# Residual split of the expert-table blocks in `hidden_and_gates`: moved from the GpSimd queue to the Vector queue and spread through its other work

A Trainium2 kernel in raw Bass, reviewed for correctness before it was run.

## The reference

~~~python
import jax, jax.numpy as jnp
from jax import lax
import numpy as np
D_MODEL = 1024
BATCH = 1
SEQ = 128
DEPTH = 1
DEC_BATCH = 1
DEC_SEQ = 1024
PAST_LEN = 128
GRID_W = 64
CHUNK = 128
EPS = 1e-6
SSD_HEADS = 8
SSD_HEADDIM = 64
SSD_WIDTH = SSD_HEADS * SSD_HEADDIM
SSD_GROUPS = 2
SSD_STATE = 128
SSD_CONV = 5
XBC_DIM = SSD_WIDTH + 2 * SSD_GROUPS * SSD_STATE
RET_HEADS = 8
RET_KDIM = 64
RET_VDIM = 64
RET_QK_WIDTH = RET_HEADS * RET_KDIM
RET_V_WIDTH = RET_HEADS * RET_VDIM
ROPE_BASE = 10000.0
MIX_WIDTH = SSD_WIDTH + RET_V_WIDTH
PROJ_WIDTH = SSD_WIDTH + XBC_DIM + 2 * SSD_HEADS + 2 * RET_QK_WIDTH + 2 * RET_V_WIDTH
PEER_HEADS = 8
PEER_NKEYS = 128
PEER_EXPERTS = PEER_NKEYS * PEER_NKEYS
PEER_QDIM = 256
PEER_HALF = PEER_QDIM // 2
PEER_TOPK = 16
PEER_BLOCK = 128
kernel_name = 'hybrid_ssd_retention_peer_diffusion_step'
def rmsnorm(x, w):
    x32 = x.astype(jnp.float32)
    y = x32 * lax.rsqrt(jnp.mean(x32 * x32, axis=-1, keepdims=True) + EPS)
    return (y * w).astype(x.dtype)
def group_norm_heads(y, w, b):
    bsz, t, h, p = y.shape
    y32 = y.astype(jnp.float32)
    mu = jnp.mean(y32, axis=-1, keepdims=True)
    var = jnp.mean(jnp.square(y32 - mu), axis=-1, keepdims=True)
    yn = ((y32 - mu) * lax.rsqrt(var + EPS)).reshape(bsz, t, h * p)
    return (yn * w + b).astype(y.dtype)
def depthwise_conv_centred(x, w, bias):
    pad = SSD_CONV // 2
    y = lax.conv_general_dilated(x, w[:, None, :], window_strides=(1,), padding=[(pad, pad)],
                                 dimension_numbers=('NWC', 'WIO', 'NWC'),
                                 feature_group_count=x.shape[-1])
    return y + bias
def rope_2d(x):
    bsz, t, h, d = x.shape
    rows_n = t // GRID_W
    row = jnp.repeat(jnp.arange(rows_n), GRID_W)
    col = jnp.tile(jnp.arange(GRID_W), rows_n)
    half = d // 2
    nf = half // 2
    inv = ROPE_BASE ** (-jnp.arange(nf, dtype=jnp.float32) / nf)
    def rot(xp, pos):
        ang = pos.astype(jnp.float32)[:, None] * inv[None, :]
        cos = jnp.cos(ang)[None, :, None, :].astype(x.dtype)
        sin = jnp.sin(ang)[None, :, None, :].astype(x.dtype)
        x1, x2 = xp[..., :nf], xp[..., nf:]
        return jnp.concatenate([x1 * cos - x2 * sin, x1 * sin + x2 * cos], axis=-1)
    return jnp.concatenate([rot(x[..., :half], row), rot(x[..., half:], col)], axis=-1)
def chunk_scan(q, k, v, log_a, s0, include_diag):
    b, t, h, n = q.shape
    p = v.shape[-1]
    nc = t // CHUNK
    dt = v.dtype
    qc = q.reshape(b, nc, CHUNK, h, n)
    kc = k.reshape(b, nc, CHUNK, h, n)
    vc = v.reshape(b, nc, CHUNK, h, p)
    cum = jnp.cumsum(log_a.astype(jnp.float32).reshape(b, nc, CHUNK, h), axis=2)
    mask = jnp.tril(jnp.ones((CHUNK, CHUNK), dtype=bool), k=0 if include_diag else -1)
    seg = cum[:, :, :, None, :] - cum[:, :, None, :, :]
    decay = jnp.exp(jnp.where(mask[None, None, :, :, None], seg, -jnp.inf)).astype(dt)
    scores = jnp.einsum('bcihn,bcjhn->bcijh', qc, kc) * decay
    y_intra = jnp.einsum('bcijh,bcjhp->bcihp', scores, vc)
    w_end = jnp.exp(cum[:, :, -1:, :] - cum).astype(dt)
    chunk_states = jnp.einsum('bcjhp,bcjhn->bchpn', vc * w_end[..., None], kc)
    chunk_decay = jnp.exp(cum[:, :, -1, :]).astype(dt)
    def step(state, inp):
        st, dec = inp
        return dec[:, :, None, None] * state + st, state
    final, starts = lax.scan(step, s0.astype(dt),
                             (jnp.moveaxis(chunk_states, 1, 0), jnp.moveaxis(chunk_decay, 1, 0)))
    starts = jnp.moveaxis(starts, 0, 1)
    y_inter = jnp.einsum('bcihn,bchpn->bcihp', qc * jnp.exp(cum).astype(dt)[..., None], starts)
    return (y_intra + y_inter).reshape(b, t, h, p), final
def bidir_scan(q, k, v_f, v_b, la_f, la_b, s0_f, s0_b):
    y_f, s_f = chunk_scan(q, k, v_f, la_f, s0_f, True)
    fl = lambda a: jnp.flip(a, axis=1)
    y_b, s_b = chunk_scan(fl(q), fl(k), fl(v_b), fl(la_b), s0_b, False)
    return y_f + fl(y_b), s_f, s_b
def token_mixers(h, s0, latent, w_in, conv_w, conv_b, dt_bias_f, dt_bias_b, a_log_f, a_log_b,
                 d_skip, ssm_norm_w, ret_logit_f, ret_logit_b, ret_gn_w, ret_gn_b, w_out):
    b, t, _ = h.shape
    proj = h @ w_in
    bounds = np.cumsum([SSD_WIDTH, XBC_DIM, 2 * SSD_HEADS, RET_QK_WIDTH, RET_QK_WIDTH, RET_V_WIDTH]).tolist()
    z, xbc, dt_raw, rq, rk, rv, rg = jnp.split(proj, bounds, axis=-1)
    xbc = jax.nn.silu(depthwise_conv_centred(xbc, conv_w, conv_b))
    xs, bm, cm = jnp.split(xbc, [SSD_WIDTH, SSD_WIDTH + SSD_GROUPS * SSD_STATE], axis=-1)
    xs = xs.reshape(b, t, SSD_HEADS, SSD_HEADDIM)
    rep = SSD_HEADS // SSD_GROUPS
    bm = jnp.repeat(bm.reshape(b, t, SSD_GROUPS, SSD_STATE), rep, axis=2)
    cm = jnp.repeat(cm.reshape(b, t, SSD_GROUPS, SSD_STATE), rep, axis=2)
    dt_f = jax.nn.softplus(dt_raw[..., :SSD_HEADS] + dt_bias_f)
    dt_b = jax.nn.softplus(dt_raw[..., SSD_HEADS:] + dt_bias_b)
    y_ssd, ssd_f, ssd_b = bidir_scan(cm, bm, xs * dt_f[..., None], xs * dt_b[..., None],
                                     -dt_f * jnp.exp(a_log_f), -dt_b * jnp.exp(a_log_b), s0[0], s0[1])
    y_ssd = (y_ssd + d_skip[:, None] * xs).reshape(b, t, SSD_WIDTH)
    y_ssd = rmsnorm(y_ssd * jax.nn.silu(z), ssm_norm_w)
    q = rq.reshape(b, t, RET_HEADS, RET_KDIM)
    k = rk.reshape(b, t, RET_HEADS, RET_KDIM) * (RET_KDIM ** -0.5)
    v = rv.reshape(b, t, RET_HEADS, RET_VDIM)
    if latent:
        q = rope_2d(q)
        k = rope_2d(k)
    la_f = jnp.broadcast_to(jax.nn.log_sigmoid(ret_logit_f), (b, t, RET_HEADS))
    la_b = jnp.broadcast_to(jax.nn.log_sigmoid(ret_logit_b), (b, t, RET_HEADS))
    y_ret, ret_f, ret_b = bidir_scan(q, k, v, v, la_f, la_b, s0[2], s0[3])
    y_ret = group_norm_heads(y_ret, ret_gn_w, ret_gn_b) * jax.nn.silu(rg)
    out = jnp.concatenate([y_ssd, y_ret], axis=-1) @ w_out
    return out, (ssd_f, ssd_b, ret_f, ret_b)
def peer(h, wq, keys, u_tab, v_tab):
    b, t, d = h.shape
    q = (h @ wq).reshape(b, t, PEER_HEADS, 2, PEER_HALF)
    s = jnp.einsum('bthsd,hskd->bthsk', q, keys).astype(jnp.float32)
    s1, i1 = lax.top_k(s[..., 0, :], PEER_TOPK)
    s2, i2 = lax.top_k(s[..., 1, :], PEER_TOPK)
    cand = (s1[..., :, None] + s2[..., None, :]).reshape(b, t, PEER_HEADS, PEER_TOPK * PEER_TOPK)
    cand_idx = (i1[..., :, None] * PEER_NKEYS + i2[..., None, :]).reshape(b, t, PEER_HEADS, PEER_TOPK * PEER_TOPK)
    top, pos = lax.top_k(cand, PEER_TOPK)
    idx = jnp.take_along_axis(cand_idx, pos, axis=-1)
    g = jax.nn.softmax(top, axis=-1).astype(h.dtype)
    n_sel = PEER_HEADS * PEER_TOPK
    nb = (b * t) // PEER_BLOCK
    hb = h.reshape(nb, PEER_BLOCK, d)
    ib = idx.reshape(nb, PEER_BLOCK, n_sel)
    gb = g.reshape(nb, PEER_BLOCK, n_sel)
    def expert_block(args):
        hx, ix, gx = args
        act = jax.nn.gelu(jnp.einsum('tkd,td->tk', u_tab[ix], hx))
        return jnp.einsum('tk,tkd->td', gx * act, v_tab[ix])
    return lax.map(expert_block, (hb, ib, gb)).reshape(b, t, d)
def trunk_layer(x, mod, s0, latent, ln1_w, ln2_w, mix_w, peer_w):
    sh1, sc1, g1, sh2, sc2, g2 = jnp.split(mod, 6, axis=-1)
    h = rmsnorm(x, ln1_w) * (1 + sc1) + sh1
    mix, states = token_mixers(h, s0, latent, *mix_w)
    x = x + g1 * mix
    h = rmsnorm(x, ln2_w) * (1 + sc2) + sh2
    x = x + g2 * peer(h, *peer_w)
    return x, states
def setup_inputs(seed: int = 0) -> dict:
    key = jax.random.key(seed)
    ks = jax.random.split(key, 32)
    f32 = jnp.float32
    nrm = lambda k, shape, scale: jax.random.normal(k, shape, f32) * scale
    def dt_bias(k):
        dt = jnp.exp(jax.random.uniform(k, (DEPTH, SSD_HEADS), f32, np.log(1e-3), np.log(1e-1)))
        return dt + jnp.log(-jnp.expm1(-dt))
    hh = jnp.arange(RET_HEADS, dtype=f32)
    gamma = 1.0 - 2.0 ** (-5.0 - hh)
    base_logit = jnp.log(gamma) + (5.0 + hh) * np.float32(np.log(2.0))
    return {
        'x_prompt': nrm(ks[0], (BATCH, SEQ, D_MODEL), 1.0),
        'x_sample': nrm(ks[1], (DEC_BATCH, DEC_SEQ, D_MODEL), 1.0),
        'state_ssd_fwd': nrm(ks[2], (DEC_BATCH, DEPTH, SSD_HEADS, SSD_HEADDIM, SSD_STATE), 0.3),
        'state_ssd_bwd': nrm(ks[3], (DEC_BATCH, DEPTH, SSD_HEADS, SSD_HEADDIM, SSD_STATE), 0.3),
        'state_ret_fwd': nrm(ks[4], (DEC_BATCH, DEPTH, RET_HEADS, RET_VDIM, RET_KDIM), 0.3),
        'state_ret_bwd': nrm(ks[5], (DEC_BATCH, DEPTH, RET_HEADS, RET_VDIM, RET_KDIM), 0.3),
        'c': nrm(ks[6], (DEC_BATCH, D_MODEL), 1.0),
        'c_ctx': nrm(ks[7], (D_MODEL,), 1.0),
        'w_mod': nrm(ks[8], (DEPTH, D_MODEL, 6 * D_MODEL), 0.5 * D_MODEL ** -0.5),
        'b_mod': nrm(ks[9], (DEPTH, 6 * D_MODEL), 0.02),
        'ln1_w': 1.0 + nrm(ks[10], (DEPTH, D_MODEL), 0.05),
        'w_in': nrm(ks[11], (DEPTH, D_MODEL, PROJ_WIDTH), D_MODEL ** -0.5),
        'conv_w': nrm(ks[12], (DEPTH, SSD_CONV, XBC_DIM), SSD_CONV ** -0.5),
        'conv_b': nrm(ks[13], (DEPTH, XBC_DIM), 0.02),
        'dt_bias_f': dt_bias(ks[14]),
        'dt_bias_b': dt_bias(ks[15]),
        'a_log_f': jnp.log(jax.random.uniform(ks[16], (DEPTH, SSD_HEADS), f32, 1.0, 16.0)),
        'a_log_b': jnp.log(jax.random.uniform(ks[17], (DEPTH, SSD_HEADS), f32, 1.0, 16.0)),
        'd_skip': 1.0 + nrm(ks[18], (DEPTH, SSD_HEADS), 0.1),
        'ssm_norm_w': 1.0 + nrm(ks[19], (DEPTH, SSD_WIDTH), 0.05),
        'ret_logit_f': base_logit[None, :] + nrm(ks[20], (DEPTH, RET_HEADS), 0.1),
        'ret_logit_b': base_logit[None, :] + nrm(ks[21], (DEPTH, RET_HEADS), 0.1),
        'ret_gn_w': 1.0 + nrm(ks[22], (DEPTH, RET_V_WIDTH), 0.05),
        'ret_gn_b': nrm(ks[23], (DEPTH, RET_V_WIDTH), 0.02),
        'w_out': nrm(ks[24], (DEPTH, MIX_WIDTH, D_MODEL), MIX_WIDTH ** -0.5),
        'ln2_w': 1.0 + nrm(ks[25], (DEPTH, D_MODEL), 0.05),
        'peer_wq': nrm(ks[26], (DEPTH, D_MODEL, PEER_HEADS * PEER_QDIM), D_MODEL ** -0.5),
        'peer_keys': nrm(ks[27], (DEPTH, PEER_HEADS, 2, PEER_NKEYS, PEER_HALF), PEER_HALF ** -0.5),
        'peer_u': nrm(ks[28], (DEPTH, PEER_EXPERTS, D_MODEL), D_MODEL ** -0.5),
        'peer_v': nrm(ks[29], (DEPTH, PEER_EXPERTS, D_MODEL), 1.0),
        'lnf_w': 1.0 + nrm(ks[30], (D_MODEL,), 0.05),
    }
def reference(x_prompt, x_sample, state_ssd_fwd, state_ssd_bwd, state_ret_fwd, state_ret_bwd, c, c_ctx,
              w_mod, b_mod, ln1_w, w_in, conv_w, conv_b, dt_bias_f, dt_bias_b, a_log_f, a_log_b, d_skip,
              ssm_norm_w, ret_logit_f, ret_logit_b, ret_gn_w, ret_gn_b, w_out, ln2_w,
              peer_wq, peer_keys, peer_u, peer_v, lnf_w):
    ctx, lat = x_prompt, x_sample
    new_ssd_f, new_ssd_b, new_ret_f, new_ret_b = [], [], [], []
    for l in range(DEPTH):
        mix_w = (w_in[l], conv_w[l], conv_b[l], dt_bias_f[l], dt_bias_b[l], a_log_f[l], a_log_b[l],
                 d_skip[l], ssm_norm_w[l], ret_logit_f[l], ret_logit_b[l], ret_gn_w[l], ret_gn_b[l], w_out[l])
        peer_w = (peer_wq[l], peer_keys[l], peer_u[l], peer_v[l])
        mod_ctx = (jax.nn.silu(c_ctx) @ w_mod[l] + b_mod[l])[None, None, :]
        mod_lat = (jax.nn.silu(c) @ w_mod[l] + b_mod[l])[:, None, :]
        nb_ctx = ctx.shape[0]
        z_ssd = jnp.zeros((nb_ctx, SSD_HEADS, SSD_HEADDIM, SSD_STATE), ctx.dtype)
        z_ret = jnp.zeros((nb_ctx, RET_HEADS, RET_VDIM, RET_KDIM), ctx.dtype)
        ctx, st = trunk_layer(ctx, mod_ctx, (z_ssd, z_ssd, z_ret, z_ret), False, ln1_w[l], ln2_w[l], mix_w, peer_w)
        new_ssd_f.append(st[0])
        new_ssd_b.append(st[1])
        new_ret_f.append(st[2])
        new_ret_b.append(st[3])
        s0_lat = (state_ssd_fwd[:, l], state_ssd_bwd[:, l], state_ret_fwd[:, l], state_ret_bwd[:, l])
        lat, _ = trunk_layer(lat, mod_lat, s0_lat, True, ln1_w[l], ln2_w[l], mix_w, peer_w)
    y_prompt = rmsnorm(ctx, lnf_w)
    y_sample = rmsnorm(lat, lnf_w)
    return (y_prompt, y_sample, jnp.stack(new_ssd_f, axis=1), jnp.stack(new_ssd_b, axis=1),
            jnp.stack(new_ret_f, axis=1), jnp.stack(new_ret_b, axis=1))
_drawn_inputs = setup_inputs
def setup_inputs(seed=0):
    import zlib
    import numpy as np
    out = dict(_drawn_inputs(seed))
    spreads = {}
    factors = {'state_ssd_bwd': 3.298,
     'state_ret_fwd': 5.086,
     'state_ret_bwd': 5.045,
     'd_skip': 3.051,
     'ssm_norm_w': 3.1,
     'ret_gn_w': 3.753,
     'ret_gn_b': 17.505}
    for name, (base, spread) in spreads.items():
        noise = np.random.default_rng([zlib.crc32(name.encode()), seed]).standard_normal(out[name].shape)
        drawn = base * np.exp(spread * noise) if base else spread * noise
        out[name] = __import__('jax').numpy.asarray(drawn.astype(out[name].dtype))
    for name, factor in factors.items():
        out[name] = (out[name] * factor).astype(out[name].dtype)
    return out
~~~

## The kernel before

This version passed the check below.

Parts that the change does not touch are left out, as marked.

~~~python
from contextlib import ExitStack
import numpy as np
import concourse.bass as bass
from concourse import mybir
F32 = mybir.dt.float32
F32R = mybir.dt.float32r
U32 = mybir.dt.uint32
ALU = mybir.AluOpType
ACT = mybir.ActivationFunctionType
AXX = mybir.AxisListType.X
UPTO = 99
P = 128
D = 1024
KD = D // P
NT = 9
T = NT * P
GT = 2
DENSE = NT - GT
TE = DENSE * P
HEADS = 8
HD = 64
W_ = HEADS * HD
XBC = 1024
TAPS = 5
PROJ = 3600
REST0 = 512 + XBC + 16
TC = PROJ - XBC
EPS = 1e-6
NKEY = 128
TOPK = 16
NSEL = HEADS * TOPK
NEG = -1e30
LOW = -3.0e38
# ... lines 34 to 50 left out
def new_sem(nc, ctx, name, sems):
    sems.append(ctx.enter_context(nc.semaphore(name)))
# ... lines 53 to 65 left out
def modulation(nc, g):
    GW = 512
    NG = 2 * D // GW
    with ExitStack() as ctx:
        sb = lambda n, s, d=F32: ctx.enter_context(nc.sbuf_tensor(n, s, d))
# ... lines 71 to 133 left out
def norm_transpose(nc, g, v):
    with ExitStack() as ctx:
        sb = lambda n, s, d=F32: ctx.enter_context(nc.sbuf_tensor(n, s, d))
# ... lines 137 to 147 left out
        H = KD // 2
# ... lines 149 to 174 left out
        def _(dve):
# ... lines 176 to 187 left out
            def scale(t, s):
                dve.wait_ge(xn_free, t + 1)
                dve.tensor_scalar(xn[s][:], g.X[:, t, :], rs[:, bass.ds(t, 1)], None, ALU.mult).then_inc(xn_ready, 1)
            def evac(t, s, seq):
                dve.wait_ge(turned, t + 1)
# ... lines 193 to 221 left out
def twin(nc, ctx, name, shape):
    off = nc.sbuf_base
    assert off % 32 == 0
    whole = ctx.enter_context(nc.sbuf_tensor(name, shape, F32))
    return whole, nc.alloc_sbuf_tensor_at(name + "_rest", shape, F32R, offset=off)
def project_in(nc, g):
    PAD = TAPS // 2
    WID = T + 4 * PAD
    LAT = P + 2 * PAD
    TG = 384
    NB = XBC // P
    NQ = 3
    with ExitStack() as ctx:
        sb = lambda n, s, d=F32: ctx.enter_context(nc.sbuf_tensor(n, s, d))
# ... lines 236 to 428 left out
        def _(dve):
            dve.sem_inc(pre_free, 2)
            dve.sem_inc(acc_free, 2)
            def rest_x(n, s):
                dve.wait_ge(wx_hi_ready, n + 1)
                dve.tensor_tensor(wx_lo[s][:], wx[s][:], f(wx_hi[s][:]), ALU.subtract).then_inc(wx_lo_ready, 1)
            def rest_t(j):
                dve.wait_ge(wt_hi_ready, j + 1)
                dve.tensor_tensor(wt_lo[j % 2][:], wt[j % 2][:], f(wt_hi[j % 2][:]), ALU.subtract).then_inc(wt_lo_ready, 1)
            for q in range(T // TG):
                cols = slice(q * TG, (q + 1) * TG)
                dve.wait_ge(h_hi_ready, q + 1)
                dve.tensor_tensor(g.hT_lo[:, :, cols], g.hT[:, :, cols], f(h_hi[:, :, cols]), ALU.subtract).then_inc(h_lo_ready, 1)
                if q < 2:
                    rest_x(q, q)
            dve.wait_ge(small, 32)
            def conv(n, s):
                dve.wait_ge(pre_ready, n + 1)
                dve.wait_ge(acc_free, n + 1)
                N = WID - 2 * PAD
# ... lines 449 to 464 left out
            dve.wait_ge(wd_hi_ready, 1)
            dve.tensor_tensor(wd_lo[:], wd[:], f(wd_hi[:]), ALU.subtract).then_inc(wd_lo_ready, 1)
            rest_t(0)
            conv(NB - 2, 0)
# ... lines 469 to 487 left out
NR = NT + 1
RSC = HD ** -0.5
def decay_terms(nc, g):
    with ExitStack() as ctx:
        sb = lambda n, s, d=F32: ctx.enter_context(nc.sbuf_tensor(n, s, d))
# ... lines 493 to 593 left out
REC = W_ + 2 * P + 2 * W_
def backward_states(nc, g):
    with ExitStack() as ctx:
        sb = lambda n, s, d=F32: ctx.enter_context(nc.sbuf_tensor(n, s, d))
# ... lines 598 to 717 left out
def forward_scan(nc, g):
    with ExitStack() as ctx:
        sb = lambda n, s, d=F32: ctx.enter_context(nc.sbuf_tensor(n, s, d))
# ... lines 721 to 803 left out
        def _(act):
            def step(n, s, seq, b):
# ... lines 806 to 809 left out
                for q in range(4):
                    z = act.activation(qkT[:, 4 * q:4 * q + 4, :].rearrange("p h t -> p (h t)"), g.ps[q][0:HD, :], ACT.Copy)
                    z.then_inc(qkT_ready, 1)
                if not isinstance(n, int):
                    act.wait_ge(M_ready, n)
                for q in range(4):
# ... lines 816 to 820 left out
                    z.then_inc(dec_ready, 1)
                if not isinstance(n, int):
                    act.wait_ge(ycat_ready, n)
                act.activation(gate[:, 0, :], zvg[s][:, 0:W_], ACT.Silu)
                act.activation(gate[:, 1, :], zvg[s][:, 2 * W_:], ACT.Silu).then_inc(gates_ready, 1)
                if not isinstance(n, int):
                    turn(n - 1, 1 - s)
                act.wait_ge(ms_ready, n + 1)
# ... lines 829 to 839 left out
        def _(dve):
# ... lines 841 to 845 left out
            PRE = own.n
# ... lines 847 to 850 left out
            def step(n, s, seq, b):
# ... lines 852 to 867 left out
                dve.sem_inc(Mr_ready, 1)
                if not isinstance(n, int):
                    mix(n - 1, 1 - s)
                dve.wait_ge(ssd_done, n + 1)
# ... lines 872 to 890 left out
                link(dve.tensor_reduce(mean[:], h8(r[:]), AXX, ALU.add))
                link(dve.tensor_scalar(mean[:], mean[:], 1.0 / HD, None, ALU.mult))
                link(dve.tensor_tensor(h8(r[:]), h8(r[:]), heads_bcast(mean[:]), ALU.subtract))
                link(dve.tensor_tensor(r2[:], r[:], r[:], ALU.mult))
                link(dve.tensor_reduce(st[:, 1:9], h8(r2[:]), AXX, ALU.add))
                link(dve.tensor_scalar(st[:, 1:9], st[:, 1:9], 1.0 / HD, EPS, ALU.mult, ALU.add))
                dve.sem_inc(ms_ready, 1)
                dve.wait_ge(new_states, n + 1)
                if not isinstance(n, int):
                    dve.wait_ge(out_stored, 64)
                dve.tensor_tensor(h8(sf[:]), h8(sf[:]), row8(g.CD, n, 0).unsqueeze(2).broadcast_to([P, HEADS, HD]), ALU.mult)
# ... lines 902 to 925 left out
        def _(pe):
            pe.wait_ge(small, 7 * 16)
            def step(n, s, seq, b):
                first = isinstance(n, int)
                pe.wait_ge(loaded[s], (n // 2) * 80 + 80)
                if not first:
                    pe.wait_ge(state_ready, n)
                qk = W_ + 2 * P
# ... lines 934 to 946 left out
                pe.wait_ge(dec_ready, n * 4 + 1)
                if not first:
                    project(n - 1)
                if not first:
                    pe.wait_ge(out_stored, 64)
                pe.wait_ge(zeroed, 1)
# ... lines 953 to 957 left out
                pe.wait_ge(M_ready, n + 1)
                if not first:
                    pe.wait_ge(mixed, n + 2)
                for h in range(HEADS):
                    cols = slice(h * HD, (h + 1) * HD)
                    mm = pe.matmul(g.ps[6][:, cols], M[:, h, :], rec[s][:, cols], start=True, stop=True)
                mm.then_inc(ssd_done, 1)
                pe.wait_ge(weighed, n * 3 + 3)
                for h in range(HEADS):
                    pe.matmul(g.ps[(7, 0)[h // 4]][:, (h % 4) * P:(h % 4 + 1) * P], qkT[:, h, :],
                              sr[:, h].rearrange("p f d -> p (f d)"), start=True, stop=True)
                pe.wait_ge(Mr_ready, n + 1)
                for h in range(HEADS):
                    cols = slice(h * HD, (h + 1) * HD)
                    mm = pe.matmul(g.ps[4][:, cols], Mr[:, h, :], zvg[s][:, W_ + h * HD:W_ + (h + 1) * HD], start=True, stop=True)
                mm.then_inc(ret_done, 1)
                for gr in range(2):
                    cols = slice(gr * 256, (gr + 1) * 256)
                    pe.matmul(g.ps[1][:, cols], rec[s][:, W_ + gr * P:W_ + (gr + 1) * P], xw[:, cols], start=True, stop=True)
                for h in range(HEADS):
                    cols = slice(h * HD, (h + 1) * HD)
                    k = rec[s][:, qk + W_ + h * HD:qk + W_ + (h + 1) * HD]
                    mm = pe.matmul(g.ps[2][0:HD, cols], k, vw[:, cols], start=True, stop=True)
                mm.then_inc(new_states, 1)
            def project(n):
                pe.wait_ge(ycat_ready, n + 1)
                for k in range(KD):
                    mm = pe.transpose(g.ps[(3, 5)[k // 4]][:, (k % 4) * P:(k % 4 + 1) * P], ycat[:, k * P:(k + 1) * P], g.ident[:])
                mm.then_inc(yT_done, 1)
                pe.wait_ge(yT_ready, n + 1)
                for q in range(2):
                    for k in range(KD):
                        mm = pe.matmul(g.ps[6 + q][:], yT[:, k, :], wo[:, k, q * 512:(q + 1) * 512], start=(k == 0), stop=(k == KD - 1))
                mm.then_inc(out_done, 1)
            steps(pe, step)
            project(NT - 1)
def top_rounds(dve, link, pad, values, best_of, place_of, lists):
    for r in range(2):
        dve.memset(pad[:], 0.0)
        for i in range(lists):
            z = dve.max(best_of(i)[:, 8 * r:8 * r + 8], values(i))
        link(z)
        dve.memset(pad[:], 0.0)
        for i in range(lists):
            z = dve.max_index(place_of(i)[:, 8 * r:8 * r + 8], best_of(i)[:, 8 * r:8 * r + 8], values(i))
        link(z)
        if r == 0:
            dve.memset(pad[:], 0.0)
            for i in range(lists):
                z = dve.match_replace(values(i), best_of(i)[:, 0:8], values(i), LOW)
            link(z)
NL = 2 * HEADS
def score_lists(nc, g):
    CH = ((0, GT * P), (GT * P, GT * P + TE // 2), (GT * P + TE // 2, T))
    f = lambda ap: ap.bitcast(F32)
    with ExitStack() as ctx:
        sb = lambda n, s, d=F32: ctx.enter_context(nc.sbuf_tensor(n, s, d))
        sems = []
        sem = lambda n: new_sem(nc, ctx, f"sl_{n}", sems)
        hg_hi, hg_lo = sb("hg_hi", [P, KD, GT * P], F32R), sb("hg_lo", [P, KD, GT * P], F32R)
        w, w_lo = zip(*(twin(nc, ctx, f"wq{i}", [P, KD, P]) for i in range(2)))
        w_hi = [sb(f"wq_hi{i}", [P, KD, P], F32R) for i in range(2)]
        pad = sb("slpad", [P, 1])
        qT = [g.big[:, 4608 + i * T:4608 + (i + 1) * T] for i in range(2)]
        sc = [g.big[:, 4608 + (2 + i) * T:4608 + (3 + i) * T] for i in range(2)]
        keys = g.big[:, 4608 + 4 * T:4608 + 4 * T + NL * NKEY].rearrange("p (h c) -> p h c", h=NL)
        keys_in, w_loaded = sem("keys"), [sem("w0"), sem("w1")]
        h_hi_ready, h_lo_ready, w_hi_ready, w_lo_ready = sem("hhi"), sem("hlo"), sem("whi"), sem("wlo")
        q_done, q_copied, s_done, s_copied, searched = sem("q"), sem("qc"), sem("s"), sem("sc"), sem("searched")
        turned, rows_copied, chain = sem("turned"), sem("rows"), sem("chain")
        ctx.callback(clear_sems, nc, sems)
        block = ctx.enter_context(nc.Block())
        halves = lambda j: (g.hT[:, j, 0:GT * P], g.hT[:, j, GT * P:T])
        @block.sync
        def _(sp):
            for j in range(2):
                sp.dma_start(w[j][:], g.wq_blocks[j]).then_inc(w_loaded[j], 16)
            sp.dma_start(keys, g.keys_T).then_inc(keys_in, 16)
            for j in range(2, NL):
                sp.wait_ge(q_done, 3 * (j - 1))
                sp.dma_start(w[j % 2][:], g.wq_blocks[j]).then_inc(w_loaded[j % 2], 16)
        @block.scalar
        def _(act):
# ... lines 1041 to 1043 left out
            def copy_scores(j):
                for m in range(3):
                    act.wait_ge(s_done, 3 * j + m + 1)
                    if m == 0 and j >= 2:
                        act.wait_ge(searched, j - 1)
                    act.activation(sc[j % 2][:, m * 3 * P:(m + 1) * 3 * P], g.ps[6 + (3 * j + m) % 2][:, 0:3 * P], ACT.Copy).then_inc(s_copied, 1)
# ... lines 1050 to 1055 left out
            for j in range(NL):
                for c, (a, b) in enumerate(CH):
                    act.wait_ge(q_done, 3 * j + c + 1)
                    if c == 0 and j >= 2:
                        act.wait_ge(s_done, 3 * (j - 1))
                    act.activation(qT[j % 2][:, a:b], g.ps[3 * (j % 2) + c][:, 0:b - a], ACT.Copy).then_inc(q_copied, 1)
# ... lines 1062 to 1071 left out
        def _(pool):
            for j in range(NL):
                pool.wait_ge(w_hi_ready, j + 1)
                pool.tensor_tensor(w_lo[j % 2][:], w[j % 2][:], f(w_hi[j % 2][:]), ALU.subtract).then_inc(w_lo_ready, 1)
        @block.vector
        def _(dve):
            own = Chain(dve, chain)
            for k in range(KD):
                few, many = halves(k)
                dve.wait_ge(h_hi_ready, k + 1)
                dve.tensor_tensor(hg_lo[:, k, :], few, f(hg_hi[:, k, :]), ALU.subtract)
                dve.tensor_tensor(g.h_lo[:, k, :], many, f(g.h_hi[:, k, :]), ALU.subtract).then_inc(h_lo_ready, 1)
            for j in range(NL):
                dve.wait_ge(s_copied, 3 * j + 3)
                top_rounds(dve, own.link, pad, lambda t: sc[j % 2][:, t * P:(t + 1) * P], lambda t: g.best[:, t, j, :],
                           lambda t: g.place[:, t, j * TOPK:(j + 1) * TOPK], NT)
                dve.sem_inc(searched, 1)
        @block.tensor
        def _(pe):
            def query(j):
                pe.wait_ge(w_lo_ready, j + 1)
                for c, (a, b) in enumerate(CH):
                    if j >= 2:
                        pe.wait_ge(q_copied, 3 * (j - 2) + c + 1)
                    for k in range(KD):
                        if j == 0 and c == 0:
                            pe.wait_ge(h_lo_ready, k + 1)
                        hi, lo = ((hg_hi[:, k, :], hg_lo[:, k, :]) if c == 0 else
                                  (g.h_hi[:, k, a - GT * P:b - GT * P], g.h_lo[:, k, a - GT * P:b - GT * P]))
                        for i, (x, h) in enumerate(((w_hi, hi), (w_hi, lo), (w_lo, hi))):
                            mm = pe.matmul(g.ps[3 * (j % 2) + c][:, 0:b - a], x[j % 2][:, k, :], h, start=(k == 0 and i == 0),
                                           stop=(k == KD - 1 and i == 2))
                    mm.then_inc(q_done, 1)
            def score(j):
# ... lines 1106 to 1126 left out
NE = NKEY
H1, BODY = 48, 8
H2 = H1 + DENSE * BODY
NU = 4
U1 = 60
V1 = 80
HALF = TE // 2
# ... lines 1134 to 1139 left out
def hidden_and_gates(nc, g):
    G, R = 8, 2
    PER = P // G
    f = lambda ap: ap.bitcast(F32)
    with ExitStack() as ctx:
        sb = lambda n, s, d=F32: ctx.enter_context(nc.sbuf_tensor(n, s, d))
# ... lines 1146 to 1148 left out
        pair = lambda n, s, d=F32: [sb(f"{n}{i}", s, d) for i in range(2)]
        uw, u_hi, u_lo = pair("uw", [P, KD, P]), pair("u_hi", [P, KD, P], F32R), pair("u_lo", [P, KD, P], F32R)
        so = pair("so", [P, HALF])
        sel3, iota, pad = sb("sel3", [P, 3, TE]), sb("iota", [P, P]), sb("hgpad", [P, 1])
        cand = g.big[:, 4608:6656].rearrange("p (h a b) -> p h a b", h=HEADS, a=TOPK)
        hit = g.big[:, 6656:8704].rearrange("p (s a) -> p s a", a=TOPK)
        placef = g.big[:, 8704:8960].rearrange("p (h s k) -> p h s k", s=2, k=TOPK)
        ab = g.big[:, 8960:9216].bitcast(U32).rearrange("p (s k) -> p s k", s=2)
        abf = g.big[:, 9216:9472].rearrange("p (s k) -> p s k", s=2)
        top = g.big[:, 9472:9600].rearrange("p (h k) -> p h k", h=HEADS)
        pos = g.big[:, 9600:9728].bitcast(U32)
        idx = g.big[:, 9728:9728 + 2 * T].rearrange("p (t s k) -> p t s k", s=2, k=NSEL)
        topv = g.big[:, 9728 + 2 * T:9728 + 3 * T].rearrange("p (t k) -> p t k", t=NT)
# ... lines 1162 to 1166 left out
        small, u_loaded, so_stored = sem("small"), psem("ul"), psem("so")
        u_hi_ready, u_lo_ready, s_done, act_done = sem("uhi"), sem("ulo"), sem("s"), sem("act")
        top_ready, exp_done, sel_ready, turned, sel_copied = sem("top"), sem("exp"), sem("sel"), sem("turned"), sem("selc")
        pair_ready, prod, copied, g_stored = sem("pair"), sem("prod"), sem("copied"), sem("gst")
        picked, row_loaded, dots_done, gelu_done, added = sem("picked"), psem("row", NU), sem("dots"), sem("gelu"), sem("added")
        chain = sem("chain")
        i16 = iota[:, 0:TOPK].unsqueeze(1).broadcast_to([P, NSEL, TOPK])
        spread = lambda s: placef[:, :, s, :].unsqueeze(2).broadcast_to([P, HEADS, TOPK, TOPK])
        ctx.callback(clear_sems, nc, sems)
        block = ctx.enter_context(nc.Block())
        @block.sync
        def _(sp):
            sp.dma_start(uw[0][:], g.u_T[0]).then_inc(u_loaded[0], 16)
            sp.dma_start(uw[1][:], g.u_T[1]).then_inc(u_loaded[1], 16)
            sp.dma_start(iota[:], g.iota_d).then_inc(small, 16)
            sp.sem_inc(so_stored[0], 16)
# ... lines 1183 to 1186 left out
            def load(e, s):
                sp.wait_ge(u_lo_ready, e - 1)
                sp.dma_start(uw[s][:], g.u_T[bass.ds(e, 1)].rearrange("o p k c -> p (o k) c")).then_inc(u_loaded[s], 16)
            load(2, 0)
            load(3, 1)
            with sp.Fori(0, NE // 2 - 2) as j:
                for s in range(2):
                    for b in range(2):
                        store(j * 2 + s, b)
                    load(j * 2 + (s + 4), s)
            for e in range(NE - 4, NE):
                for b in range(2):
                    store(e, b)
            for b in range(2):
                sp.wait_ge(so_stored[b], 16 * (NE + 1))
        @block.scalar
        def _(act):
            def split_u(e, s, j):
                act.wait_ge(u_loaded[s], j * 16 + 16)
                act.activation(u_hi[s][:], uw[s][:], ACT.Copy).then_inc(u_hi_ready, 1)
            def gelu(e, s):
                for b in range(2):
# ... lines 1209 to 1231 left out
            def evacuate(d, i, q):
                r = d * PER + 4 * i + q
                if i == 0 and q == 0:
                    act.wait_ge(g_stored, d * 16 + 16)
                for b in range(2):
                    act.wait_ge(prod, r * 2 + b + 1)
                    t = (4 * i + q) * G + b * (G // 2)
                    act.activation(out[:, :, t:t + G // 2].rearrange("p c t -> p t c"),
                                   g.ps[2 * (q % 2) + b][:].rearrange("p (t c) -> p t c", c=P), ACT.Copy).then_inc(copied, 1)
            with act.Fori(0, DENSE) as d:
                for k in range(BODY):
                    e, s = d * BODY + (H1 + k), k % 2
                    j = d * (BODY // 2) + (H1 + k) // 2
                    if k < 4:
                        for q in range(4):
                            evacuate(d, k, q)
                    plain(e, s, j)
                    if k == 3:
                        act.wait_ge(copied, d * (2 * PER) + 2 * PER + 2 * R)
                        act.dma_start(g.gates_d.rearrange("b a t -> a b t")[:, :, bass.ds(d * P, P)], out).then_inc(g_stored, 16)
            plain(H2, 0, H2 // 2)
            plain(H2 + 1, 1, H2 // 2)
            act.wait_ge(dots_done, GT * NSEL)
            act.activation(g.dots, g.dots, ACT.Gelu_apprx_tanh).then_inc(gelu_done, 1)
            with act.Fori(H2 // 2 + 1, NE // 2 - 1) as j:
                plain(j * 2, 0, j)
                plain(j * 2 + 1, 1, j)
            gelu(NE - 2, 0)
            gelu(NE - 1, 1)
            act.wait_ge(g_stored, 16 * (DENSE + 1))
        @block.gpsimd
        def _(pool):
            def gather(n, table, q, i):
                pool.indirect_dma_start(rows[n % NU], None, table, bass.IndirectOffsetOnAxis(ap=g.pick[q][:, i:i + 1], axis=0)).then_inc(row_loaded[n % NU], 16)
            def low(e):
                pool.wait_ge(u_hi_ready, e + 1)
                pool.tensor_tensor(u_lo[e % 2][:], uw[e % 2][:], f(u_hi[e % 2][:]), ALU.subtract).then_inc(u_lo_ready, 1)
            low(0)
            low(1)
            for e in range(NE):
                if e == 8:
                    pool.wait_ge(picked, 1)
                if e < H1:
                    turn = slots_between(U1, 8, H1 - 3, e)
                else:
                    turn = range(min(u_slot(e), GT * NSEL), min(u_slot(e + 1), GT * NSEL))
                for n in turn:
                    if n >= NU:
                        pool.wait_ge(dots_done, n - NU + 1)
                    gather(n, g.u_rows, n // NSEL, n % NSEL)
                if e == H2 + 3:
                    pool.wait_ge(dots_done, GT * NSEL)
                for n in slots_between(V1, H2 + 3, NE - 1, e):
                    if n >= NU:
                        pool.wait_ge(added, n - NU + 1)
                    gather(n, g.v_rows, n % 2, n // 2)
                if e + 2 < NE:
                    low(e + 2)
        @block.vector
        def _(dve):
            own = Chain(dve, chain)
            link = own.link
            def dot(n):
                dve.wait_ge(row_loaded[n % NU], 16 * (n // NU + 1))
                z = dve.tensor_tensor_reduce(rows[n % NU], rows[n % NU], g.hrow[:, n // NSEL], 1.0, 0.0, ALU.mult, ALU.add, g.dots[:, n // NSEL, n % NSEL:n % NSEL + 1])
                z.then_inc(dots_done, 1)
            def dots(n, many):
                for i in range(n, min(n + many, GT * NSEL)):
                    dot(i)
                return n + many
            def choose(t, n, many):
                dve.tensor_copy(placef.rearrange("p h s k -> p (h s) k"), g.place[:, t])
                b4 = g.best[:, t].rearrange("p (h s) k -> p h s k", s=2)
                link(dve.tensor_tensor(cand, b4[:, :, 0, :].unsqueeze(3).broadcast_to([P, HEADS, TOPK, TOPK]),
                                       b4[:, :, 1, :].unsqueeze(2).broadcast_to([P, HEADS, TOPK, TOPK]), ALU.add))
                n = dots(n, many // 4)
                top_rounds(dve, link, pad, lambda i: cand[:, i].rearrange("p a b -> p (a b)"), lambda i: top[:, i, :],
                           lambda i: pos[:, i * TOPK:(i + 1) * TOPK], HEADS)
                n = dots(n, many - 3 * (many // 4))
                dve.tensor_tensor(topv[:, t].rearrange("p (h k) -> p h k", h=HEADS), top, top[:, :, 0:1].broadcast_to([P, HEADS, TOPK]), ALU.subtract)
                dve.tensor_scalar(ab[:, 0], pos, 4, None, ALU.logical_shift_right)
                link(dve.tensor_scalar(ab[:, 1], pos, 15, None, ALU.bitwise_and))
                link(dve.tensor_copy(abf, ab))
                h4 = hit.rearrange("p (h k) a -> p h k a", h=HEADS)
                for s in range(2):
                    link(dve.tensor_tensor(hit, abf[:, s].unsqueeze(2).broadcast_to([P, NSEL, TOPK]), i16, ALU.is_equal))
                    link(dve.tensor_tensor(h4, h4, spread(s), ALU.mult))
                    link(dve.tensor_reduce(idx[:, t, s], hit, AXX, ALU.add))
                    n = dots(n, many // 4)
                return n
            dve.wait_ge(small, 16)
            n = 0
            for t in range(NT):
                n = choose(t, n, 0 if t < GT else (9 if t < 6 else 8))
                if t == GT - 1:
                    for q in range(GT):
                        link(dve.tensor_scalar(first[:, q], idx[:, q, 0], float(NKEY), None, ALU.mult))
                        link(dve.tensor_tensor(g.pick[q], first[:, q], idx[:, q, 1], ALU.add))
                    dve.sem_inc(picked, 1)
            assert n == U1
            dve.sem_inc(top_ready, 1)
            dve.wait_ge(exp_done, 1)
            every = topv.rearrange("p t k -> p (t k)").rearrange("p (l k) -> p l k", k=TOPK)
            link(dve.tensor_reduce(den, every, AXX, ALU.add))
            link(dve.reciprocal(den, den))
            link(dve.tensor_tensor(every, every, den.unsqueeze(2).broadcast_to([P, NT * HEADS, TOPK]), ALU.mult))
            for q in range(GT):
                z = dve.tensor_copy(g.gate01[q], topv[:, q])
            link(z)
            dve.sem_inc(sel_ready, 1)
            dve.wait_ge(sel_copied, DENSE)
            numbers = iota[:].unsqueeze(1).broadcast_to([P, G, P])
            def group(r):
                s = r % R
                if r >= R:
                    dve.wait_ge(prod, 2 * (r - R) + 2)
                for q in range(G):
                    t = r * G + q
                    dve.tensor_scalar(one[s][:, q], iota[:], sel3[:, 0, t:t + 1], sel3[:, 2, t:t + 1], ALU.is_equal, ALU.mult)
                dve.tensor_tensor(two[s], numbers, sel3[:, 1, r * G:(r + 1) * G].unsqueeze(2).broadcast_to([P, G, P]),
                                  ALU.is_equal).then_inc(pair_ready, 1)
            for d in range(DENSE):
                for k in range(BODY):
                    if k < 4:
                        for q in range(4):
                            group(d * PER + 4 * k + q)
                    n = dots(n, 3 if k < 4 else 4)
            dve.wait_ge(gelu_done, 1)
            for q in range(GT):
                link(dve.tensor_tensor(g.coef[:, q], g.dots[:, q], g.gate01[q], ALU.mult))
            for n in range(V1):
                q, i, m = n % 2, n // 2, GT * NSEL + n
                dve.wait_ge(row_loaded[n % NU], 16 * (m // NU + 1))
                if n < GT:
                    z = dve.tensor_scalar(g.hrow[:, q], rows[n % NU], g.coef[:, q, i:i + 1], None, ALU.mult)
                else:
                    dve.wait_ge(added, n - 1)
                    z = dve.scalar_tensor_tensor(g.hrow[:, q], rows[n % NU], g.coef[:, q, i:i + 1], g.hrow[:, q], ALU.mult, ALU.add)
                z.then_inc(added, 1)
        @block.tensor
        def _(pe):
            def half(e, s, b, first=False):
                if b == 0:
                    pe.wait_ge(u_lo_ready, e + 1)
                if not first:
                    pe.wait_ge(act_done, e * 2 + (b - 3))
                for k in range(KD):
                    for i, (u, h) in enumerate(((u_hi, g.h_hi), (u_hi, g.h_lo), (u_lo, g.h_hi))):
                        mm = pe.matmul(g.ps[4 + 2 * s + b][:, 0:HALF], u[s][:, k, :], h[:, k, b * HALF:(b + 1) * HALF],
                                       start=(k == 0 and i == 0), stop=(k == KD - 1 and i == 2))
                mm.then_inc(s_done, 1)
            def hidden(e, s, first=False):
                half(e, s, 0, first)
                half(e, s, 1, first)
            def product(d, i, q):
                r = d * PER + 4 * i + q
                pe.wait_ge(pair_ready, r + 1)
                for b in range(2):
                    pe.wait_ge(copied, r * 2 + b + 1)
                    for c in range(G // 2):
                        mm = pe.matmul(g.ps[2 * (q % 2) + b][:, c * P:(c + 1) * P], one[q % R][:, b * (G // 2) + c], two[q % R][:, b * (G // 2) + c],
                                       start=True, stop=True)
# ... lines 1394 to 1407 left out
            with pe.Fori(0, DENSE) as d:
                for k in range(BODY):
                    e, s = d * BODY + (H1 + k), k % 2
                    for b in range(2):
# ... lines 1412 to 1414 left out
                        half(e, s, b)
            with pe.Fori(H2 // 2, NE // 2) as j:
                hidden(j * 2, 0)
                hidden(j * 2 + 1, 1)
VA, VB = 104, GT * NSEL - V1 - 104
def outputs(nc, g):
    RING, TA, TB = 4, 4, DENSE - 4
    N = 2 * NE
    f = lambda ap: ap.bitcast(F32)
    with ExitStack() as ctx:
        sb = lambda n, s, d=F32: ctx.enter_context(nc.sbuf_tensor(n, s, d))
# ... lines 1426 to 1444 left out
        def _(sp):
            def loads(p, e, j):
                c0, c1 = span(p)
                for s in range(RING):
                    sp.wait_ge(o_done, p * NE + e + (s + 1))
                    one = bass.ds(e + s, 1)
                    sp.dma_start(vw[s][:], g.peer_v[:, one, :].rearrange("p o d -> p (o d)")).then_inc(v_loaded[s], 16)
                    sp.dma_start(a[s][:, 0:c1 - c0], g.s_d[one, :, c0:c1].rearrange("o p t -> p (o t)")).then_inc(a_loaded[s], 16)
                    sp.dma_start(gt[s][:, 0:c1 - c0], g.gates_d[one, :, c0:c1].rearrange("o p t -> p (o t)")).then_inc(a_loaded[s], 16)
            for p in range(2):
                with sp.Fori(0, NE // RING) as j:
                    loads(p, j * RING, j)
            for t in range(NT):
# ... lines 1458 to 1462 left out
        def _(act):
            def ready(p, e, j, which):
                c0, c1 = span(p)
                for s in which:
                    act.wait_ge(v_loaded[s], j * 16 + (p * NE // RING + 1) * 16)
                    act.activation(v_hi[s][:], vw[s][:], ACT.Copy).then_inc(v_hi_ready, 1)
                    act.wait_ge(a_ready, p * NE + e + (s + 1))
                    act.activation(a_hi[s][:, 0:c1 - c0], a[s][:, 0:c1 - c0], ACT.Copy).then_inc(a_hi_ready, 1)
            with act.Fori(0, NE // RING // 2) as j:
                ready(0, j * RING, j, range(RING))
            for dst, src in ((x[:], g.x1_d.rearrange("(t p) d -> p t d", p=P)), (g2[:, 0], bcast_rows(g.mod_d[0, 5 * D:6 * D])),
                             (g2[:, 1], bcast_rows(g.mod_d[1, 5 * D:6 * D])), (lnf[:], bcast_rows(g.lnf))):
                act.dma_start(dst, src).then_inc(small, 16)
            with act.Fori(NE // RING // 2, NE // RING) as j:
                ready(0, j * RING, j, range(RING))
            ready(1, 0, 0, range(RING - 1))
            act.wait_ge(o_done, RING + NE)
            for m in range(2 * TA):
                act.activation(ya[:, m // 2, (m % 2) * 512:(m % 2 + 1) * 512], g.ps[m][:], ACT.Copy).then_inc(ya_done, 1)
            ready(1, 0, 0, range(RING - 1, RING))
            with act.Fori(1, NE // RING - 2) as j:
                ready(1, j * RING, j, range(RING))
            act.wait_ge(ms_ready, 1)
            act.activation(ss[:, 0:6], ss[:, 0:6], ACT.Sqrt).then_inc(root_done, 1)
            with act.Fori(NE // RING - 2, NE // RING) as j:
                ready(1, j * RING, j, range(RING))
            act.wait_ge(ms_ready, 2)
            act.activation(ss[:, 6:9], ss[:, 6:9], ACT.Sqrt).then_inc(root_done, 1)
        @block.gpsimd
        def _(pool):
            for n in range(VA + VB):
                m = V1 + n
                if n >= NU:
                    pool.wait_ge(added, n - NU + 1)
                pool.indirect_dma_start(rows[n % NU], None, g.v_rows, bass.IndirectOffsetOnAxis(ap=g.pick[m % 2][:, m // 2:m // 2 + 1], axis=0)).then_inc(row_loaded[n % NU], 16)
        @block.vector
        def _(dve):
# ... lines 1500 to 1507 left out
            def gated(p, e):
                c0, c1 = span(p)
                n, s = p * NE + e, e % RING
                dve.wait_ge(a_loaded[s], 32 * (n // RING + 1))
                dve.tensor_tensor(a[s][:, 0:c1 - c0], a[s][:, 0:c1 - c0], gt[s][:, 0:c1 - c0], ALU.mult).then_inc(a_ready, 1)
                dve.wait_ge(v_hi_ready, n + 1)
                dve.tensor_tensor(v_lo[s][:], vw[s][:], f(v_hi[s][:]), ALU.subtract).then_inc(v_lo_ready, 1)
                dve.wait_ge(a_hi_ready, n + 1)
                dve.tensor_tensor(a_lo[s][:, 0:c1 - c0], a[s][:, 0:c1 - c0], f(a_hi[s][:, 0:c1 - c0]), ALU.subtract).then_inc(a_lo_ready, 1)
            def square(c, t, y):
                seq = min(t, 1)
# ... lines 1519 to 1521 left out
            def scale(c, t):
                dve.scalar_tensor_tensor(x[:, t], x[:, t], ss[:, c:c + 1], lnf[:], ALU.mult, ALU.mult).then_inc(fin, 1)
            for e in range(NE):
                gated(0, e)
                for n in slots_between(VA, 0, NE, e):
                    add_row(n)
            dve.wait_ge(small, 64)
            for e in range(NE):
                gated(1, e)
                for n in slots_between(VB, 0, 96, e):
# ... lines 1532 to 1563 left out
        def _(pe):
            pe.sem_inc(o_done, RING)
            def products(p, e, first=False, last=False):
                for s in range(RING):
                    pe.wait_ge(v_lo_ready, p * NE + e + (s + 1))
                    pe.wait_ge(a_lo_ready, p * NE + e + (s + 1))
                    begin, end = first and s == 0, last and s == RING - 1
                    for t in range(TA if p == 0 else TB):
# ... lines 1572 to 1584 left out
def program(nc, g, ctx):
    sb = lambda n, s, d=F32: ctx.enter_context(nc.sbuf_tensor(n, s, d))
    g.ps = [ctx.enter_context(nc.psum_tensor(f"ps{i}", [P, 512], F32)) for i in range(8)]
# ... lines 1588 to 1591 left out
    with nc.sbuf_tensor("X0", [P, NT, D], F32) as g.X:
# ... lines 1593 to 1595 left out
    with ExitStack() as mixer:
        sb = lambda n, s, d=F32: mixer.enter_context(nc.sbuf_tensor(n, s, d))
# ... lines 1598 to 1604 left out
    with nc.sbuf_tensor("X1", [P, NT, D], F32) as g.X:
        norm_transpose(nc, g, 1)
    with nc.sbuf_tensor("hrow", [P, GT, D], F32) as g.hrow:
# ... lines 1608 to 1611 left out
        with ExitStack() as wide:
            sb = lambda n, s, d=F32: wide.enter_context(nc.sbuf_tensor(n, s, d))
# ... lines 1614 to 1631 left out
def kernel(**inputs):
    import concourse.bacc as bacc
    from concourse.bass_utils import run_bass_kernel_spmd
    A = {k: np.asarray(v) for k, v in inputs.items()}
# ... lines 1636 to 1638 left out
    arrays = {
# ... lines 1640 to 1657 left out
        "mneg_d": f(np.tile(np.stack([np.where(tok[None] < tok[:, None], NEG, 0), np.where(tok[None] >= tok[:, None], NEG, 0)], 1)
# ... lines 1659 to 1679 left out
    for name, a in arrays.items():
        g.__dict__[name] = nc.dram_tensor(name, a.shape, mybir.dt.from_np(a.dtype), kind="ExternalInput").ap()
    scratch = {"mod_d": (2, 6 * D), "xbc_d": (XBC, T), "tok_d": (T, TC), "rec_d": (T, REC), "x1_d": (T, D),
               "gates_d": (NKEY, P, TE), "s_d": (NKEY, P, TE)}
    for name, shape in scratch.items():
        g.__dict__[name] = nc.dram_tensor(name, shape, F32, kind="Internal").ap()
# ... lines 1686 to 1688 left out
    for name, shape in outs.items():
        g.__dict__[name] = nc.dram_tensor(name, shape, F32, kind="ExternalOutput").ap()
# ... lines 1691 to 1697 left out
~~~

## The change

Each of the 128 expert blocks of `u_T` is split into a rounded part `u_hi` and a residual `u_lo` for the three-product matmul. The residual subtraction ran on GpSimd between row gathers; here it moves to the Vector engine, which is the faster engine for a two-input elementwise op, and GpSimd is left with gathers only. A helper `low()` draws block numbers from an iterator and is called at fixed points of the selection, one-hot, dot and row-accumulation phases, so that each residual is ready near the time TensorE reaches its block. `top_rounds` gains an optional `between` callback to host one of these calls.

~~~diff
--- before.py
+++ after.py
@@ -990,9 +990,9 @@
                         mm = pe.matmul(g.ps[6 + q][:], yT[:, k, :], wo[:, k, q * 512:(q + 1) * 512], start=(k == 0), stop=(k == KD - 1))
                 mm.then_inc(out_done, 1)
             steps(pe, step)
             project(NT - 1)
-def top_rounds(dve, link, pad, values, best_of, place_of, lists):
+def top_rounds(dve, link, pad, values, best_of, place_of, lists, between=None):
     for r in range(2):
         dve.memset(pad[:], 0.0)
         for i in range(lists):
             z = dve.max(best_of(i)[:, 8 * r:8 * r + 8], values(i))
@@ -1005,8 +1005,10 @@
             dve.memset(pad[:], 0.0)
             for i in range(lists):
                 z = dve.match_replace(values(i), best_of(i)[:, 0:8], values(i), LOW)
             link(z)
+            if between is not None:
+                between()
 NL = 2 * HEADS
 def score_lists(nc, g):
     CH = ((0, GT * P), (GT * P, GT * P + TE // 2), (GT * P + TE // 2, T))
     f = lambda ap: ap.bitcast(F32)
@@ -1262,13 +1264,8 @@
         @block.gpsimd
         def _(pool):
             def gather(n, table, q, i):
                 pool.indirect_dma_start(rows[n % NU], None, table, bass.IndirectOffsetOnAxis(ap=g.pick[q][:, i:i + 1], axis=0)).then_inc(row_loaded[n % NU], 16)
-            def low(e):
-                pool.wait_ge(u_hi_ready, e + 1)
-                pool.tensor_tensor(u_lo[e % 2][:], uw[e % 2][:], f(u_hi[e % 2][:]), ALU.subtract).then_inc(u_lo_ready, 1)
-            low(0)
-            low(1)
             for e in range(NE):
                 if e == 8:
                     pool.wait_ge(picked, 1)
                 if e < H1:
@@ -1284,14 +1281,17 @@
                 for n in slots_between(V1, H2 + 3, NE - 1, e):
                     if n >= NU:
                         pool.wait_ge(added, n - NU + 1)
                     gather(n, g.v_rows, n % 2, n // 2)
-                if e + 2 < NE:
-                    low(e + 2)
         @block.vector
         def _(dve):
             own = Chain(dve, chain)
             link = own.link
+            blocks = iter(range(NE))
+            def low():
+                e = next(blocks)
+                dve.wait_ge(u_hi_ready, e + 1)
+                dve.tensor_tensor(u_lo[e % 2][:], uw[e % 2][:], f(u_hi[e % 2][:]), ALU.subtract).then_inc(u_lo_ready, 1)
             def dot(n):
                 dve.wait_ge(row_loaded[n % NU], 16 * (n // NU + 1))
                 z = dve.tensor_tensor_reduce(rows[n % NU], rows[n % NU], g.hrow[:, n // NSEL], 1.0, 0.0, ALU.mult, ALU.add, g.dots[:, n // NSEL, n % NSEL:n % NSEL + 1])
                 z.then_inc(dots_done, 1)
@@ -1303,11 +1303,13 @@
                 dve.tensor_copy(placef.rearrange("p h s k -> p (h s) k"), g.place[:, t])
                 b4 = g.best[:, t].rearrange("p (h s) k -> p h s k", s=2)
                 link(dve.tensor_tensor(cand, b4[:, :, 0, :].unsqueeze(3).broadcast_to([P, HEADS, TOPK, TOPK]),
                                        b4[:, :, 1, :].unsqueeze(2).broadcast_to([P, HEADS, TOPK, TOPK]), ALU.add))
+                low()
                 n = dots(n, many // 4)
                 top_rounds(dve, link, pad, lambda i: cand[:, i].rearrange("p a b -> p (a b)"), lambda i: top[:, i, :],
-                           lambda i: pos[:, i * TOPK:(i + 1) * TOPK], HEADS)
+                           lambda i: pos[:, i * TOPK:(i + 1) * TOPK], HEADS, low)
+                low()
                 n = dots(n, many - 3 * (many // 4))
                 dve.tensor_tensor(topv[:, t].rearrange("p (h k) -> p h k", h=HEADS), top, top[:, :, 0:1].broadcast_to([P, HEADS, TOPK]), ALU.subtract)
                 dve.tensor_scalar(ab[:, 0], pos, 4, None, ALU.logical_shift_right)
                 link(dve.tensor_scalar(ab[:, 1], pos, 15, None, ALU.bitwise_and))
@@ -1316,11 +1318,14 @@
                 for s in range(2):
                     link(dve.tensor_tensor(hit, abf[:, s].unsqueeze(2).broadcast_to([P, NSEL, TOPK]), i16, ALU.is_equal))
                     link(dve.tensor_tensor(h4, h4, spread(s), ALU.mult))
                     link(dve.tensor_reduce(idx[:, t, s], hit, AXX, ALU.add))
+                    low()
                     n = dots(n, many // 4)
                 return n
             dve.wait_ge(small, 16)
+            low()
+            low()
             n = 0
             for t in range(NT):
                 n = choose(t, n, 0 if t < GT else (9 if t < 6 else 8))
                 if t == GT - 1:
@@ -1329,8 +1334,9 @@
                         link(dve.tensor_tensor(g.pick[q], first[:, q], idx[:, q, 1], ALU.add))
                     dve.sem_inc(picked, 1)
             assert n == U1
             dve.sem_inc(top_ready, 1)
+            low()
             dve.wait_ge(exp_done, 1)
             every = topv.rearrange("p t k -> p (t k)").rearrange("p (l k) -> p l k", k=TOPK)
             link(dve.tensor_reduce(den, every, AXX, ALU.add))
             link(dve.reciprocal(den, den))
@@ -1354,13 +1360,16 @@
                 for k in range(BODY):
                     if k < 4:
                         for q in range(4):
                             group(d * PER + 4 * k + q)
+                    low()
                     n = dots(n, 3 if k < 4 else 4)
             dve.wait_ge(gelu_done, 1)
             for q in range(GT):
                 link(dve.tensor_tensor(g.coef[:, q], g.dots[:, q], g.gate01[q], ALU.mult))
             for n in range(V1):
+                if n % 3 == 0 and H2 + 1 + n // 3 < NE:
+                    low()
                 q, i, m = n % 2, n // 2, GT * NSEL + n
                 dve.wait_ge(row_loaded[n % NU], 16 * (m // NU + 1))
                 if n < GT:
                     z = dve.tensor_scalar(g.hrow[:, q], rows[n % NU], g.coef[:, q, i:i + 1], None, ALU.mult)
~~~

## The check

The check is the build for the chip, then a run in the instruction-level simulator with its race detector on. The run must end, and the outputs must be finite and agree with the reference within bounds. The ways it can end:

A. it passes
B. a data race: two accesses to the same memory (SBUF, PSUM or DRAM) that nothing orders, a PSUM bank conflict among them
C. a semaphore race: a wait that different increments can meet, or an increment or clear that is not ordered with a wait and can change what the wait sees
D. deadlock or hang: instructions wait on each other for ever, whether the build finds the cycle, the simulator stops, or the run times out
E. NaN or inf turns up in an output or on the way
F. wrong values: finite, but they differ from the reference by more than the check allows
G. a read of memory that was never written or still holds another tile's data, or an access out of bounds
H. the build refuses the kernel: no space, an operand or instruction that the hardware rules do not allow, or a check of the builder such as low-precision accumulation
I. the chip stops the program with an error

## The review, before the run

**Buffers of the moved op.**
- `low()` reads `uw[e % 2]` and `u_hi[e % 2]` and writes `u_lo[e % 2]`. It waits `dve.wait_ge(u_hi_ready, e + 1)`, as GpSimd did.
- SP reloads `uw` only after `sp.wait_ge(u_lo_ready, e - 1)`, so the reload follows the subtraction that reads the old block.
- ACT must see block e-2 finished on PE before it overwrites `u_hi`. The `u_hi_ready` wait therefore also orders the `u_lo` rewrite after PE's last read. No new race shows here.
- Operands, dtypes and partitions are unchanged, and the same F32R subtract on `dve` is used in `score_lists`.
- `low()` shares no memory with the `link` chain around it.

**Gathers without the old throttle.** They are still held by `picked`, `dots_done` and `added`. Dots total 60 + 7·(4·3 + 4·4) = 256, which matches `GT * NSEL`.

**Dense loop.** `group` for q=2 and q=3 needs only the products of q=0 and q=1. PE appears to issue those before `half(e, s, 0)` (three lines are hidden), so putting `low()` after four groups is safe.

**Count of `low()` calls.** PE needs `pe.wait_ge(u_lo_ready, e + 1)` for e = 0..127, so 128 increments.
- Before the loops: 2.
- Each `choose`: one after `cand`, one from `between` (inside `if r == 0`, so once), one after `top_rounds`, two in the `s` loop. That is 5, times NT = 9, giving 45.
- After `top_ready`: 1. The running total is 48 = H1.
- Dense loop: 7·8 = 56. The running total is 104 = H2, covering blocks 0..103.
- Row loop: `if n % 3 == 0 and H2 + 1 + n // 3 < NE` holds for n//3 = 0..22, giving 23.
- Total: 127. Block 127 never gets a residual, and `hidden(j * 2 + 1, 1)` with j = 63 waits for 128.

The guard is written as if the first call in that loop were block 105, but the iterator hands out 104 there.

**An earlier cycle at block 104.** After the dense loop DVE stops at `dve.wait_ge(gelu_done, 1)` with `u_lo_ready` at 104. ACT raises `gelu_done` only after `plain(H2, 0, H2 // 2)` and `plain(H2 + 1, 1, H2 // 2)`.

The body of `plain` is hidden, but its calls run to e = 125 and are followed only by `gelu(NE - 2, 0)` and `gelu(NE - 1, 1)`. So `plain(e)` must contain `gelu(e)`, which waits on `s_done` for block e.

Block 104 on PE needs `u_lo_ready >= 105`. That increment is the first `low()` of the row loop, which DVE reaches only after `gelu_done`. The ring is:
- DVE waits for ACT (`gelu_done`).
- ACT waits for PE (`s_done` of block 104).
- PE waits for DVE (`u_lo_ready` 105).

Block 105 has the same problem, so two residuals are needed ahead of that wait. In the old version GpSimd issued `low(104)` and `low(105)` without looking at `gelu_done`, so the ring did not exist.

**Same test at the H1 boundary.** Exactly 48 residuals are issued before `dve.wait_ge(exp_done, 1)`, which covers blocks 0..47. This is enough if ACT runs its exponential after those blocks, although that code is hidden.

**Numerics.** The subtraction is identical, so finite wrong values are not the concern. A late block would stop PE, not let it read stale data.

**Least trusted place:** the stretch from the end of the dense loop through `dve.wait_ge(gelu_done, 1)` to the guarded `low()` in the row loop. Even if the hidden `plain` broke the ring at 104, the total of 127 against 128 would still stop PE.

Chances: A 2%, B 2%, C 1%, D 92%, E 0.5%, F 1%, G 0.5%, H 1%, I 0%.

Forecast: D

## The result

The version deadlocked.

~~~text
DeadlockException: Deadlock detected!
simulate(): machine quiescent with 7 timeline(s) still parked — deadlock:
  core 0 I-12344: parked on SemWait { wait: SyncWait { sync_type: semaphore, id: 169, ant_name: Some("hg_gelu"), wait_mode: sem_ge_imm, wait_value: Some(1), wait_reg: None }, receive_overhead_ns: 7 }
  core 0 I-12346: parked on DeviceAcquire { device: Engine { engine: DVE, component: WAIT_STAGE }, role: OTHER, parts: DeviceParts { mask: 65535, mode: 0 } }
  core 0 I-12348: parked on DeviceAcquire { device: Engine { engine: DVE, component: WAIT_STAGE }, role: OTHER, parts: DeviceParts { mask: 65535, mode: 0 } }
  core 0 I-17851: parked on SemWait { wait: SyncWait { sync_type: semaphore, id: 105, ant_name: Some("hg_ulo"), wait_mode: sem_ge_reg, wait_value: None, wait_reg: Some("SP_tmp_7850") }, receive_overhead_ns: 0 }
  core 0 I-17935: parked on SemWait { wait: SyncWait { sync_type: semaphore, id: 105, ant_name: Some("hg_ulo"), wait_mode: sem_ge_reg, wait_value: None, wait_reg: Some("PE_tmp_13681") }, receive_overhead_ns: 12 }
  core 0 I-8418: parked on SemWait { wait: SyncWait { sync_type: semaphore, id: 104, ant_name: Some("hg_s"), wait_mode: sem_ge_imm, wait_value: Some(209), wait_reg: None }, receive_overhead_ns: 4 }
  core 0 I-9539: parked on SemWait { wait: SyncWait { sync_type: semaphore, id: 168, ant_name: Some("hg_added"), wait_mode: sem_ge_imm, wait_value: Some(1), wait_reg: None }, receive_overhead_ns: 8 }
  Core 0: DVE waits for ACT, ACT waits for PE, PE waits for DVE.
  The program has branches, so an instruction said to be still to come may never run.
  Core 0: DVE is stuck at I-12344 (TensorTensor, kernel.py:1368): hg_gelu (Sem169) is 0 and must be >= 1. ACT I-8434 (Activation, kernel.py:1257) would add 1, but comes 10 instructions after I-8418, where ACT is stuck.
  Core 0: ACT is stuck at I-8418 (EventSemaphore, just before kernel.py:1213): hg_s (Sem104) is 208 and must be >= 209. PE I-13712 (Matmult, kernel.py:1389) would add 1, but comes 24 instructions after I-17935, where PE is stuck; 3 more instructions would add to it.
  Core 0: PE is stuck at I-17935 (FusedRegOps, just before kernel.py:1389): hg_ulo (Sem105) is 104 and must be >= 105. DVE I-12349 (TensorTensor, kernel.py:1293) would add 1, but comes 3 instructions after I-12344, where DVE is stuck; 22 more instructions would add to it.
[cut]
~~~

## The repair

A later version passed the same check. Against the failing version:

~~~diff
--- before.py
+++ after.py
@@ -1357,23 +1357,25 @@
                 dve.tensor_tensor(two[s], numbers, sel3[:, 1, r * G:(r + 1) * G].unsqueeze(2).broadcast_to([P, G, P]),
                                   ALU.is_equal).then_inc(pair_ready, 1)
             for d in range(DENSE):
                 for k in range(BODY):
                     if k < 4:
                         for q in range(4):
                             group(d * PER + 4 * k + q)
                     low()
                     n = dots(n, 3 if k < 4 else 4)
+            low()
+            low()
             dve.wait_ge(gelu_done, 1)
             for q in range(GT):
                 link(dve.tensor_tensor(g.coef[:, q], g.dots[:, q], g.gate01[q], ALU.mult))
             for n in range(V1):
-                if n % 3 == 0 and H2 + 1 + n // 3 < NE:
+                if n % 3 == 0 and H2 + 2 + n // 3 < NE:
                     low()
                 q, i, m = n % 2, n // 2, GT * NSEL + n
                 dve.wait_ge(row_loaded[n % NU], 16 * (m // NU + 1))
                 if n < GT:
                     z = dve.tensor_scalar(g.hrow[:, q], rows[n % NU], g.coef[:, q, i:i + 1], None, ALU.mult)
                 else:
                     dve.wait_ge(added, n - 1)
                     z = dve.scalar_tensor_tensor(g.hrow[:, q], rows[n % NU], g.coef[:, q, i:i + 1], g.hrow[:, q], ALU.mult, ALU.add)
                 z.then_inc(added, 1)
~~~

## Which parts matter

Each of these was run through the same check:

- only the part of the repair at lines 1366 to 1366 (from `dve.wait_ge(gelu_done, 1)`) of the failing version: was refused by the build ("AssertionError: assertion failed: bass.cur_block.is_none() /   line 1703, in kernel: program(nc, g, ctx) /   line 1630, in program: hidden_and_gates(nc, g)")
- only the part of the repair at lines 1370 to 1370 (from `if n % 3 == 0 and H2 + 1 + n // 3 < NE:`) of the failing version: deadlocked, as before

## Why

**The fault.** In the stretch from block 104 on, the residuals that PE needs are issued by DVE only after a wait that itself needs PE.

Code order on each engine, outside the dense loops:
- **DVE:** `dve.wait_ge(gelu_done, 1)` stands first. The coefficient products follow, then the row loop, whose first action at n = 0 is `low()`.
- **ACT:** `plain(H2, 0, H2 // 2)` and `plain(H2 + 1, 1, H2 // 2)` stand first. The activation with `.then_inc(gelu_done, 1)` follows.
- **PE:** in `half`, `pe.wait_ge(u_lo_ready, e + 1)` stands first. The block's matmuls and `mm.then_inc(s_done, 1)` follow.

**The arithmetic.** `low()` is called twice before the selection, 5 · 9 = 45 times in `choose`, once after `top_ready`, and 7 · 8 = 56 times in the dense loop. That is 104 calls, covering blocks 0 to 103.

DVE then reaches its wait with `hg_ulo` at 104, the value the tool reports. PE needs 105 for block 104. ACT needs `hg_s` at 2 · 104 + 1 = 209, the first half of block 104, and finds 208. The increment of `hg_ulo` sits on DVE at line 1293, three instructions behind the stuck one. DVE waits for ACT, ACT for PE, PE for DVE.

Before the change, GpSimd issued `low(e + 2)` at trip e. The residuals of blocks 104 and 105 came from trips 102 and 103, with no wait on `gelu_done` ahead of them.

Two other parked waits look like consequences. SP waits for `hg_ulo` before a reload. The wait for `hg_added` of 1 fits the GpSimd gather at n = 4, since `added` rises only after DVE passes its wait.

**A second shortage.** The guard `H2 + 1 + n // 3 < NE` admits n // 3 from 0 to 22, which is 23 calls. The tool agrees: one increment plus "22 more". The total is 127 against 128 blocks, so block 127 would never get a residual. The ring at 104 comes first, so no run shows a stop at 127.

**The repair.** Two `low()` calls ahead of `dve.wait_ge(gelu_done, 1)` raise the count to 106. That lets PE finish blocks 104 and 105, so ACT can reach `gelu_done`. This removes the ring itself.

The guard `H2 + 2 + n // 3 < NE` admits 22 calls, so the total is 106 + 22 = 128.

The runs of parts show that both are needed:
- The guard alone gives 126 calls and leaves DVE's wait where it was. It deadlocked as before.
- The two calls alone give 106 + 23 = 129 draws from `iter(range(NE))`, one more than it holds. The build stopped with `assertion failed: bass.cur_block.is_none()`. An exhausted `next(blocks)` raised inside an open block, with clean-up then failing, would fit this message.

The `between` argument and the calls in `choose`, after `top_ready` and in the dense loop are not at fault. The repair keeps them, and the run reached 104 through them.

**Not settled.** The exception behind the build's assertion is not printed. One call ahead of the wait with the old guard would total 128, but was not run. By the code it should still stop: `plain` must include `gelu` of its own block, since only the last two blocks get a `gelu` after the loops. Block 105 would then need `hg_ulo` at 106.

## On a chip

The ring is made of ordinary semaphore waits in the program, so a chip would hang at the same place. This rests on the code and on the Trainium skill's "Debugging Trainium Hangs", which names an unsatisfiable set of semaphore waits as a cause of kernel hangs; such a run ends in an execution timeout.

## The review in hindsight

The review was right, and the deciding step was the count of `low()` calls phase by phase. It reached 104 at the end of the dense loop and compared that with what PE needs before ACT can raise `gelu_done`. Its ring, "DVE waits for ACT (`gelu_done`)", "ACT waits for PE (`s_done` of block 104)", "PE waits for DVE (`u_lo_ready` 105)", is the one the tool printed, with the same block and the same value.

It recovered the hidden content of `plain` from visible lines: the calls end at block 125 and are followed only by `gelu(NE - 2, 0)` and `gelu(NE - 1, 1)`. The parked wait for 209 bears that out. The 23 calls it counted in the row loop match the tool's one plus 22, and its statement that two residuals are needed matches the repair.

## What to carry to other kernels

When work moves from one engine's queue to another, it inherits every wait that stands before it there. For each wait on the new queue, count how many increments have been issued by then and how many the signalling side needs before it can answer. Count the total over all phases against the number of consumers as well. Adding calls ahead of a wait changes that total, and here correcting either the placement or the guard alone still failed.
